# A change to a kernel

A Trainium2 kernel in raw Bass. Each change is traced through the code before it is run; then its result is given, and at the end why.

## The inputs

From the reference program:

~~~python
D_MODEL = 1024
BATCH = 1
SEQ = 128
DEPTH = 2
DEC_BATCH = 1
DEC_SEQ = 512
PAST_LEN = 128
GRID_W = 64
H_A = 4
DK_A = 128
DV_A = 128
CONV_K = 3
CHUNK = 64
H_B = 4
DQK_B = 64
DV_B = 2 * DQK_B
H_C = 8
NOPE_C = 128
ROPE_C = 64
V_C = 128
Q_LORA = 384
KV_LORA = 256
D_FF = 2816
N_EXPERTS = 8
TOP_K = 2
D_FF_EXPERT = 1408
ROPE_BASE = 10000.0
Q_BLOCK = 128
EPS = 1e-6
EVEN_IN_SIZES = (H_A * DK_A, H_A * DK_A, H_A * DV_A, H_A * DV_A, H_A, H_A, H_A, H_A,
                 H_B * 2 * DQK_B, H_B * 2 * DQK_B, H_B * DV_B)
EVEN_IN = sum(EVEN_IN_SIZES)
ODD_IN = Q_LORA + KV_LORA + ROPE_C
kernel_name = 'hybrid_deltanet_diffattn_mla_dit_step'
f32 = jnp.float32
~~~

The reference program's inputs, by name, type and shape:

~~~text
x_prompt: float32 [1, 128, 1024]
x_sample: float32 [1, 512, 1024]
state_delta: float32 [1, 1, 2, 4, 128, 128]
cache_diff_k: float32 [1, 1, 4, 128, 128]
cache_diff_v: float32 [1, 1, 4, 128, 128]
cache_mla_ckv: float32 [1, 1, 128, 256]
cache_mla_krope: float32 [1, 1, 128, 64]
c: float32 [1, 1024]
c_ctx: float32 [1024]
mod_w: float32 [2, 1024, 6144]
mod_b: float32 [2, 6144]
norm_mix: float32 [2, 1024]
norm_ffn: float32 [2, 1024]
final_norm: float32 [1024]
ev_w_in: float32 [1, 1024, 3600]
ev_conv_w: float32 [1, 3, 1536]
ev_a_log: float32 [1, 2, 4]
ev_dt_bias: float32 [1, 2, 4]
ev_onorm: float32 [1, 128]
ev_lambda: float32 [1, 4, 64]
ev_subln: float32 [1, 128]
ev_w_out: float32 [1, 1024, 1024]
ffn_w_gu: float32 [1, 1024, 5632]
ffn_w_down: float32 [1, 2816, 1024]
od_w_in: float32 [1, 1024, 704]
od_q_norm: float32 [1, 384]
od_kv_norm: float32 [1, 256]
od_w_uq: float32 [1, 384, 1536]
od_w_ukv: float32 [1, 256, 2048]
od_w_out: float32 [1, 1024, 1024]
moe_router: float32 [1, 1024, 8]
moe_w_gu: float32 [1, 8, 1024, 2816]
moe_w_down: float32 [1, 8, 1408, 1024]
~~~

## The kernel

This version passes the check below. Parts that the changes do not touch are left out, as marked.

~~~python
from contextlib import ExitStack
import numpy as np
import concourse.bass as bass
from concourse import mybir
ALU = mybir.AluOpType
ACT = mybir.ActivationFunctionType
AX = mybir.AxisListType
F32 = mybir.dt.float32
U32 = mybir.dt.uint32
I32 = mybir.dt.int32
F32R = mybir.dt.float32r
P = 128
D = 1024
KD = D // P
MODS = 2 * 6 * D // 256
MOD_FIRST = 2 * D // 256
SEQ, DEC_SEQ, PAST = 128, 512, 128
T = SEQ + DEC_SEQ
NT = T // P
# ... lines 20 to 26 left out
NE = 8
EC = 1408 // P
EP = (EC + 1) // 2
WS = 5
# ... lines 31 to 39 left out
IT = 2 * P
ITEMS = (2 * T + NE * (IT - 1)) // IT
TURNS = max(NE, 2 * T // (P + 1))
I_N, I_BIG, I_SMALL, I_WHERE = ITEMS + 1, ITEMS + 2, ITEMS + 3, ITEMS + 4
LK = 11
X_BACK = 27
C_ID, C_ONE, C_TRI, C_NEG, C_LVL, C_ROT = 0, 128, 256, 512, 768, 768 + LEVELS * 256
C_IOTA = C_ROT + 128
C_EPS = C_IOTA + IT
# ... lines 49 to 52 left out
S_NORM, S_MODB, S_CONV = 0, 40, 136
S_ONORM, S_SUBLN, S_QN, S_KVN, S_DTB, S_ALOG, S_C = 172, 173, 174, 177, 179, 187, 195
S_COLS = S_C + 16
class Ring:
    def __init__(self, slots):
        self.slots, self.used, self.stages = slots, [0] * slots, {}
    def plan(self, stage, each, turns=1):
        per = [(each - s + self.slots - 1) // self.slots for s in range(self.slots)]
        self.stages[stage] = (list(self.used), per, each, turns)
        self.used = [u + turns * p for u, p in zip(self.used, per)]
    def use(self, stage, j, turn=0):
        before, per, _, _ = self.stages[stage]
# ... lines 65 to 68 left out
        self.eng, self.sem, self.n, self.off = eng, sem, 0, 0
# ... lines 70 to 74 left out
    def then(self, ins):
        self.did(ins)
        self.sync()
# ... lines 78 to 100 left out
def program(nc, I, O):
    with ExitStack() as ctx:
        def sb(name, shape, dt=F32):
            return ctx.enter_context(nc.sbuf_tensor(name, shape, dt))
        def sem(name):
            return ctx.enter_context(nc.semaphore(name))
        with ExitStack() as plain:
            cst = plain.enter_context(nc.sbuf_tensor("cst", [P, CST], F32))
            wring = plain.enter_context(nc.sbuf_tensor("wring", [P, WS, WB], F32))
            hT = plain.enter_context(nc.sbuf_tensor("hT", [P, KD, T], F32))
            tmp = plain.enter_context(nc.sbuf_tensor("tmp", [P, KD * T], F32))
            arena = plain.enter_context(nc.sbuf_tensor("arena", [P, 25600], F32))
# ... lines 113 to 118 left out
        expf = sb("expf", [P, 1024])
        xT = sb("xT", [P, KD * T])
        cossin = sb("cossin", [P, 2, DEC_SEQ])
        wsm = sb("wsm", [P, S_COLS])
# ... lines 123 to 127 left out
        modcol = sb("modcol", [P, 12 * 16])
        modA = sb("modA", [P, 4, KD, 2])
        rstd = sb("rstd", [P, T])
        gates_sb = sb("gates_sb", [P, 5 * 16])
        dsm = sb("dsm", [P, 7, 2, NT, H])
        att = sb("att", [P, 16])
        slot_i = att[:, 0:2 * NT].bitcast(I32).rearrange("p (a t) -> p a t", a=2)
# ... lines 135 to 141 stand in the diff
        tokw = dsm[:, 0, :, :, 0]
        ps = ctx.enter_context(nc.psum_tensor("ps", [P, 4, 1024], F32))
        def pair(slot, n=HT):
            return ps[:, slot, :].rearrange("p (b n) -> p b n", b=2)[:, :, 0:n]
        ident, ones = cst[:, C_ID:C_ID + P], cst[:, C_ONE:C_ONE + P]
        tri = [cst[:, C_TRI + d * P:C_TRI + (d + 1) * P] for d in range(2)]
        rot = cst[:, C_ROT:C_ROT + P]
        iota = cst[:, C_IOTA:C_IOTA + IT]
        eps = cst[:, C_EPS:C_EPS + 1]
        cos, sin = cossin[:, 0, :], cossin[:, 1, :]
        def chunks(base, n, width):
            return arena[:, base:base + n * width].rearrange("p (n w) -> p n w", n=n)
# ... lines 154 to 157 left out
        xc = xT[:, :].rearrange("p (k t) -> p k t", k=KD)
# ... lines 159 to 185 left out
        actT = chunks(0, FC, T)
        hhi, hlo = exact(0, NT, D), exact(5120, NT, D)
        whi = [arena_x[:, base:base + WB] for base in (10240, 10240 + WB, 10240 + 2 * WB, 22016, 0, WB)]
        whi_pairs = [exact(10240, 2, WB), exact(9216, 2, 7680)[:, :, 5120:5120 + WB], exact(0, 2, WB)]
        ahi, alo = exact(16384, EC, IT), exact(19200, EC, IT)
        sel = exact(22016, NT, IT)
# ... lines 192 to 198 stand in the diff
                    + [exact(FC * T, 2, T)[:, k, :] for k in range(2)])
        dhi = exact((FC + 2) * T, 4, LK * P)
        eo_hi, eo_lo = exact(0, KD, T), exact(10240, KD, T)
        eo_w = [arena_x[:, base:base + WB] for base in (15360, 15360 + WB, 20480)]
        sg = arena[:, FC * T:(FC + 2) * T].rearrange("p (b t) -> p b t", b=2)
# ... lines 204 to 254 left out
            sem(n) for n in ("eo_hi_ready", "eo_lo_ready", "eo_whi_ready", "eo_wlo_ready"))
        top_ready, top_exp = sem("top_ready"), sem("top_exp")
        hhi_ready, oh_ready, items_ready, sel_ready, silu_ready = (
# ... lines 258 to 266 stand in the diff
            sem(n) for n in ("dhi_ready", "dlo_ready", "lead_ready", "left_ready", "left_pool_ready"))
        ex_hi_ready, ex_lo_ready, ehi_ready, elo_ready = (
            sem(n) for n in ("ex_hi_ready", "ex_lo_ready", "ehi_ready", "elo_ready"))
# ... lines 270 to 277 left out
        kv_out, state_out, mla_out, y_out = (sem(n) for n in ("kv_out", "state_out", "mla_out", "y_out"))
        astep = Steps(nc.scalar, act_step)
        R = Ring(4)
# ... lines 281 to 302 left out
        ITEM = (["gu0"] + [x for p in range(1, EP) for x in (f"gu{p}", f"tr{p - 1}")]
                + ["dn0", f"tr{EP - 1}"] + [f"xt{q}" for q in range(4)] + ["dn1"])
        RT = ["lg", ("ht", 0), "lt", ("ht", 1), "cnt", ("ht", 2), ("ht", 3), ("ht", 4)]
        for stage, each, turns in (
                ("lam", 2, 1), ("norm0", 1, 1), ("mod", 4, MOD_FIRST // 2), ("qkv", 12, 1), ("z", 4, 1), ("gat", 1, 1),
                ("qk", 16, 1), ("l2", 8, 1), ("vb", NT, 1), ("att0", len(plan_b), 1), ("obn", H, 1),
                ("cum", 1, 1), ("tri", len(TRI), 1), ("scan", len(STEP), 1), ("eo", len(EO), 1),
# ... lines 310 to 321 stand in the diff
                return *R_end.use(stage, j, turn), end_full, end_free
            return *R.use(stage, j, turn), ps_full, ps_free
        def filled(last, stage, j, turn=0):
            s, _, written, _ = slot_use(stage, j, turn)
            last.then_inc(written[s], 1)
        def freed(last, stage, j, turn=0):
            s, _, _, free = slot_use(stage, j, turn)
            last.then_inc(free[s], 1)
        def take(stage, j, turn=0):
            s, n, _, free = slot_use(stage, j, turn)
            if not (isinstance(n, int) and n == 0):
                nc.tensor.wait_ge(free[s], n)
            return s
        def full(eng, stage, j, turn=0):
            s, n, written, _ = slot_use(stage, j, turn)
            eng.wait_ge(written[s], n + 1)
            return s
        def done(eng, stage, j, turn=0):
            s, n, _, free = slot_use(stage, j, turn)
            eng.wait_ge(free[s], n + 1)
# ... lines 342 to 366 left out
        def wuse(stage, j, turn=0):
# ... lines 368 to 371 left out
            before = (len(order) - s + WS - 1) // WS if s < WS else 0
            per = (EC + 6 - s + WS) // (WS + 1)
            return s, turn * per + before + j // (WS + 1)
        def block(stage, j, turn=0):
# ... lines 376 to 378 left out
        def load(sync, stage, j, turn=0, expert=0):
            dram, size, each, _, _ = loads[stage]
# ... lines 381 to 399 left out
        def kn_lo(c):
            if c < 6:
                s, _ = wuse("oo", c // 2 % 2, c // 4)
                return wring_x[:, s, c % 2 * TK:(c % 2 + 1) * TK]
            base = (23808, 19968)[c - 6]
            return arena_x[:, base:base + TK]
        def load_stage(sync, stage):
            each, turns = loads[stage][2:4]
            if stage == "mod2":
                sync.wait_ge(rows_zero, 1)
                for half in range(2):
                    a = IT + half * ITEMS * P
                    sync.dma_start(rows_dram[a:a + ITEMS * P, :].rearrange("(m p) c -> p m c", p=P),
                                   spread(zeros, 1, ITEMS)).then_inc(y_out_rows[half], 16)
# ... lines 414 to 446 left out
        def load_moe(sync, j, turn, expert):
            s, n = wuse("moe", j, turn)
            at = ITEM.index
            if j >= WS + 1:
                full(sync, "moe", at(f"gu{(j - WS - 1) // 2}"), turn)
            elif j in (0, 1, 5):
                full(sync, "moe", at("dn0"), turn - 1)
# ... lines 454 to 460 stand in the diff
                half, part = (j - EC) // 3, (j - EC) % 3
                size = wsize(j)
                src = I["w_mdn"][bass.ds(expert * 2 + half, 1), :, part * WB:part * WB + size]
            sync.dma_start(wslot[s][:, 0:size], src.rearrange("a p n -> p (a n)")).then_inc(w_full[s], 16)
        def load_items(sync):
            n = items_of(sync)
            at = ITEM.index
# ... lines 468 to 486 left out
        def store_y(act, half, turn):
            done(act, "moe", ITEM.index(f"dn{half}"), turn)
            act.dma_start(
                rows_dram[bass.ds(turn * IT, IT), half * 512:(half + 1) * 512].rearrange("(m p) c -> p m c", p=P),
                yrow[half]).then_inc(y_out_rows[half], 16)
        def expert_of(sync, item):
            return sync.value_load(item_expert[0:1, bass.ds(item, 1)], min_val=0, max_val=NE - 1)
        def mm(out, lhsT, rhs, first, last):
            return nc.tensor.matmul(out, lhsT, rhs, start=first, stop=last)
        def pe_linear(stage, j, turn, weights, source, n=HT, h_base=None):
# ... lines 497 to 580 left out
        def act_norm(act, n, x_done, meanwhile=lambda: None):
            act.preload_act_table_set(LOG_EXP)
            for k in range(KD):
                x_done(act, k)
                nc.scalar.activation(tc[:, k, :], xc[:, k, :], ACT.Square).then_inc(sq_ready, 1)
            meanwhile()
            s = full(act, f"norm{n}", 0)
            astep.then(nc.scalar.activation(rstd[:, :].rearrange("p (b n) -> p b n", b=2), pair(s), ACT.Ln,
                                            bias=eps, scale=1.0 / D))
            freed(nc.scalar.activation(rstd[:, :], rstd[:, :], ACT.Exp, scale=-0.5), f"norm{n}", 0)
            if n < 4:
                m = (0, 3, 6, 9)[n]
                act.wait_ge(modA_ready, n + 1)
                for k in range(KD):
                    act.wait_ge(hs_ready, 8 * n + k + 1)
                    if n in (1, 2):
                        for a, b, c in SEGS:
                            nc.scalar.activation((fh[0], oi_hi)[n - 1][:, k, a:b], hT[:, k, a:b], ACT.Identity,
                                                 bias=modcol[:, m * 16 + 2 * k + c:m * 16 + 2 * k + c + 1])
                    for a, b, c in SEGS:
                        last = nc.scalar.activation(hT[:, k, a:b], hT[:, k, a:b], ACT.Identity,
                                                    bias=modcol[:, m * 16 + 2 * k + c:m * 16 + 2 * k + c + 1])
                    last.then_inc(h_ready, 1)
        def pe_norm(n):
# ... lines 605 to 607 left out
            parts = single + [summed] if n in (0, 2) else [summed] + single
            for i, (k, sem_, count) in enumerate(parts):
# ... lines 610 to 633 left out
        def act_colsquares(groups):
            i = 0
            for group in groups:
                for src, _, _ in group:
                    nc.scalar.activation(tc[:, i, :], src, ACT.Square).then_inc(cn_sq, 1)
                    i += 1
        def act_colnorm(act, stage, groups, base, scale, squared=False):
            if not squared:
                act_colsquares(groups)
            first = [sum(len(group) for group in groups[:g]) for g in range(len(groups))]
            for four in range(0, len(groups), 4):
                gs = range(four, min(four + 4, len(groups)))
                for g in gs:
                    s = full(act, stage, g)
                    last = nc.scalar.activation(tc[:, first[g], :].rearrange("p (b n) -> p b n", b=2), pair(s), ACT.Ln,
                                                bias=eps, scale=scale[g])
                    if g == gs[-1]:
                        astep.then(last)
                for g in gs:
                    s, _ = R.use(stage, g)
                    nc.scalar.activation(tc[:, first[g], :], tc[:, first[g], :], ACT.Exp, scale=-0.5
                                         ).then_inc(ps_free[s], 1)
        def pe_colnorm(stage, groups, base):
            i = 0
            for g, group in enumerate(groups):
                s = take(stage, g)
                nc.tensor.wait_ge(cn_sq, base + i + len(group))
# ... lines 661 to 724 left out
        def act_ehi(act, n):
# ... lines 726 to 729 left out
            nc.scalar.activation(ehi[n % 3], wring[:, s, :], ACT.Copy).then_inc(ehi_ready, 1)
# ... lines 731 to 740 left out
        def act_even_in(act):
            for k in range(KD):
                act.wait_ge(h_ready, k + 1)
                nc.scalar.activation(h_hi[:, k, :], hT[:, k, :], ACT.Copy).then_inc(ex_hi_ready, 1)
            act_ehi(act, 2)
            act_ehi(act, 3)
            for c in range(12):
# ... lines 748 to 752 left out
                nc.scalar.activation(raw[:, 2 + HT:2 + T], ps[:, s, 512:512 + HT], ACT.Copy).then_inc(ps_free[s], 1)
# ... lines 754 to 766 left out
            nc.scalar.activation(wsm[:, S_ALOG:S_ALOG + 8], wsm[:, S_ALOG:S_ALOG + 8], ACT.Exp).then_inc(gate_e, 1)
            act.wait_ge(gate_e, 1)
            nc.scalar.activation(dsm[:, 2, :, :, :].rearrange("p a t h -> p (a t h)"),
                                 dsm[:, 2, :, :, :].rearrange("p a t h -> p (a t h)"), ACT.Ln,
                                 bias=ones[:, 0:1]).then_inc(gate_l, 1)
            act.wait_ge(qkv_ready, 12)
            act_colsquares(l2_groups)
            for c in range(8):
# ... lines 775 to 778 left out
                nc.scalar.activation(qkraw[:, c % 2, :].rearrange("p (b n) -> p b n", b=2), pair(s), ACT.Copy,
                                     scale=64 ** -0.5 if c < H else 1.0).then_inc(ps_free[s], 1)
        def dve_rope(st, raw_in, dst, s, prompt=True):
# ... lines 782 to 785 left out
        def dve_even_in(dve, st):
# ... lines 787 to 800 left out
            nc.vector.tensor_copy(gates_sb[:, :], ps[:, s, 0:80]).then_inc(ps_free[s], 1)
# ... lines 802 to 830 left out
        def attention(heads, streams, lag, stage, order, scores, values, probs, turned, item_base, first_width, take_out,
# ... lines 832 to 863 left out
                        done(nc.tensor, stage, at[("turn", i, 0)])
# ... lines 865 to 904 left out
            def act(eng):
                for i in range(len(items) + lag):
# ... lines 907 to 913 left out
                    if i >= lag:
                        s = full(eng, stage, at[("turn", i - lag, 0)])
                        w = P if items[i - lag][1] == 0 else T
                        nc.scalar.activation(turned(i - lag)[:, 0:w], ps[:, s, 0:w], ACT.Copy).then_inc(ps_free[s], 1)
# ... lines 918 to 942 left out
        def act_oohi(act, n, part):
# ... lines 944 to 946 left out
            nc.scalar.activation(oohi[n][:, a], wring[:, s, a], ACT.Copy).then_inc(oohi_ready, 1)
# ... lines 948 to 999 left out
        def rows_cleared(eng):
            for half in range(2):
                eng.wait_ge(y_out_rows[half], 16)
        def pool_delta(pool):
# ... lines 1004 to 1017 left out
            nc.gpsimd.tensor_tensor(diag, diag, ident, ALU.add).then_inc(diag_ready, 1)
# ... lines 1019 to 1437 left out
        def act_eo_hi(act, k):
            nc.scalar.activation(eo_hi[:, k, :], hT[:, k, :], ACT.Copy).then_inc(eo_hi_ready, 1)
        def act_eo_heads(act, part):
            done(act, "eo", EO.index(("on", part)))
            for t in NORMED[part]:
                a = slice(t * P, (t + 1) * P)
                nc.scalar.activation(eo_hi[:, 0:H, a], hT[:, 0:H, a], ACT.Copy).then_inc(eo_hi_ready, 1)
# ... lines 1445 to 1456 left out
        def act_eo_whi(act, n):
# ... lines 1458 to 1463 left out
            nc.scalar.activation(eo_w[n % 3], wring[:, s, :], ACT.Copy).then_inc(eo_whi_ready, 1)
# ... lines 1465 to 1477 left out
        def pe_eo_part(s, c, w, h, ks, first=False, stop=False):
# ... lines 1479 to 1593 left out
        def act_fhi(act, j):
# ... lines 1595 to 1598 left out
            nc.scalar.activation(fhi[:, j % 3, :], wring[:, s, :], ACT.Copy).then_inc(fhi_ready, 1)
        def dve_flo(dve, j):
            dve.wait_ge(fhi_ready, j + 1)
            s = wuse("fgu", j)[0]
            nc.vector.tensor_tensor(wring_x[:, s, :], wring[:, s, :], fhi[:, j % 3, :].bitcast(F32), ALU.subtract).then_inc(flo_ready, 1)
# ... lines 1604 to 1607 left out
        def act_early_lead(act, k):
            done(act, "fgu", 2 * k + 1)
            nc.scalar.activation(act_lead[k], actT[:, k, :], ACT.Copy).then_inc(lead_ready, 1)
        def act_lead_parts(act):
# ... lines 1612 to 1615 left out
            for k in LEADS[4:]:
                nc.scalar.activation(act_lead[k], actT[:, k, :], ACT.Copy).then_inc(lead_ready, 1)
# ... lines 1618 to 1622 left out
        def act_dhi(act, b, turn):
# ... lines 1624 to 1627 left out
            nc.scalar.activation(dhi[:, b, :], wslot[s][:, 0:LK * P], ACT.Copy).then_inc(dhi_ready, 1)
        def dve_dlo(dve, b, turn):
            dve.wait_ge(dhi_ready, turn * 4 + dplace(b, turn))
            s = wuse("fdn", b, turn)[0]
            nc.vector.tensor_tensor(wslot_x[s][:, 0:LK * P], wslot[s][:, 0:LK * P], dhi[:, b, :].bitcast(F32),
                                    ALU.subtract).then_inc(dlo_ready, 1)
# ... lines 1634 to 1698 left out
        def pe_oi(s, c, w, h, ks, first=False, stop=False):
# ... lines 1700 to 1704 left out
        def act_oi_w(act, n):
            s, use = wuse("oi", n)
            act.wait_ge(w_full[s], 16 * (use + 1))
            nc.scalar.activation(oi_w[n], wring[:, s, :], ACT.Copy).then_inc(oi_whi_ready, 1)
# ... lines 1709 to 1746 left out
        def pe_up(s, weights, h, n, first=False, stop=False):
# ... lines 1748 to 1806 left out
        def act_odd_in(act):
# ... lines 1808 to 1817 left out
            for k in range(3):
                nc.scalar.activation(cq_hi[:, k, :], cq[:, k, :], ACT.Copy).then_inc(cq_hi_ready, 1)
            act.wait_ge(cn_out, 14)
            act.wait_ge(mla_caches_in, 32)
            for k in range(2):
                nc.scalar.activation(ckv_hi[:, k, :], ckv[:, k, :], ACT.Copy).then_inc(ckv_hi_ready, 1)
        def act_odd_qkv(act):
            scale = 192 ** -0.5
# ... lines 1826 to 1831 left out
            for c in range(4):
# ... lines 1833 to 1835 left out
                nc.scalar.activation(qraw[:, c % 2, :].rearrange("p (b n) -> p b n", b=2), pair(s), ACT.Copy,
                                     scale=scale).then_inc(ps_free[s], 1)
# ... lines 1838 to 1841 left out
        def dve_odd(dve, st):
# ... lines 1843 to 1849 left out
            for c in range(HC):
                dve.wait_ge(qkhi_ready, c + 1)
                s, _ = R.use("uqn", c)
# ... lines 1853 to 1874 left out
            for c in range(HC):
# ... lines 1876 to 1879 left out
                s, _ = R.use("kn", c)
# ... lines 1881 to 1887 left out
        MISC = 4096
        def rows8(k, n=NE):
            return tmp[:, MISC + 64 * k:MISC + 64 * k + NT * n].rearrange("p (t e) -> p t e", e=n)
        rt = gates_sb[:, 0:NT * NE].rearrange("p (t e) -> p t e", e=NE)
# ... lines 1892 to 1894 left out
        cnt, tiles_e, bigs, smalls, to_big, to_small, big1, small1, in_big, in_first, at_small, d_second, d_first, at_second = (
# ... lines 1896 to 1898 left out
        base = rows8(0)
# ... lines 1900 to 1912 left out
            done(nc.tensor, "rt", RT.index("lg"))
# ... lines 1914 to 1934 left out
        def dve_router(dve, st):
            dve.wait_ge(mla_out, 32)
            s = full(dve, "rt", RT.index("lt"))
            freed(nc.vector.tensor_copy(gates_sb[:, 0:NT * NE], ps[:, s, 0:NT * NE]), "rt", RT.index("lt"))
# ... lines 1939 to 1945 left out
            nc.vector.tensor_tensor(tw, top[:, :, 1], top[:, :, 0], ALU.subtract).then_inc(top_ready, 1)
# ... lines 1947 to 1960 left out
            nc.vector.tensor_copy(cnt, ps[:, s, NT * NE:(NT + 1) * NE]).then_inc(ps_free[s], 1)
# ... lines 1962 to 1970 left out
            n_big, n_small = to_big[:, NE - 1:NE], to_small[:, NE - 1:NE]
# ... lines 1972 to 2006 left out
            st.then(nc.vector.tensor_tensor(base, base, pos, ALU.add))
            st.then(nc.vector.tensor_tensor(pos, base, prd, ALU.add))
            for i, o in enumerate((oh1, oh2)):
                st.then(nc.vector.tensor_tensor(prd, pos, o, ALU.mult))
                st.then(nc.vector.tensor_reduce(slot_of[:, i, :], prd, AX.X, ALU.add))
            nc.vector.tensor_copy(slot_i[:, :, :], slot_of[:, :, :]).then_inc(slot_ready, 1)
# ... lines 2013 to 2021 stand in the diff
            nc.vector.tensor_tensor(hlo[:, t, :], ps[:, s, :], hhi[:, t, :].bitcast(F32), ALU.subtract
                                    ).then_inc(ps_free[s], 1)
        def dve_select(st):
            for t in range(NT):
                last = nc.vector.tensor_scalar(sel[:, t, :], iota, slot_of[:, 0, t:t + 1], None, ALU.is_equal)
# ... lines 2027 to 2033 left out
        def act_whi(act, b, i):
            s, n = wuse("moe", b, i)
            act.wait_ge(w_full[s], 16 * (n + 1))
            if b >= WS + 1:
                full(act, "moe", ITEM.index(f"gu{(b - WS - 1) // 2}"), i)
            elif b in (0, 1, 5):
                full(act, "moe", ITEM.index("dn0"), i - 1)
# ... lines 2041 to 2047 stand in the diff
            s, size = wuse("moe", b, i)[0], wsize(b)
            eng.tensor_tensor(wslot_x[s][:, 0:size], wslot[s][:, 0:size], whi[b % 6][:, 0:size].bitcast(F32), ALU.subtract
# ... lines 2050 to 2067 left out
                    done(nc.tensor, "rt", RT.index(("ht", NT - 1)))
# ... lines 2069 to 2087 left out
        def pe_item(i, tiles):
            at = ITEM.index
            def turned(p):
                done(nc.tensor, "moe", at(f"gu{p}"), i)
# ... lines 2092 to 2096 left out
            done(nc.tensor, "moe", at("xt3"), i - 1)
            for p in range(EP):
# ... lines 2099 to 2110 left out
                for m in range(tiles):
                    for k in range(KD):
                        x, a = xpart(0, k)[:, m * P:(m + 1) * P], slice(k * 256, (k + 1) * 256)
                        if len(both) == 2 and p % 3 < 2:
                            first = wuse("moe", both[0], i)[0]
# ... lines 2116 to 2123 left out
            for half in range(2):
# ... lines 2125 to 2127 left out
                for b in range(3):
                    blk, ks = EC + 3 * half + b, range(4 * b, min(4 * b + 4, EC))
                    if half == 0:
                        done(nc.tensor, "moe", at(f"tr{ks[-1] // 2}"), i)
# ... lines 2132 to 2144 left out
                    if half == 1 and b < 2:
                        last.then_inc(w_used, 1)
# ... lines 2147 to 2149 left out
        def pe_turn_x(i):
            nc.tensor.wait_ge(x_rows_in, i * 16 + 16)
            for q in range(4):
                s = take("moe", ITEM.index(f"xt{q}"), i)
                for k in range(2):
                    for m in range(2):
                        last = nc.tensor.transpose(ps[:, s, k * IT + m * P:k * IT + (m + 1) * P],
                                                   xt[:, m, (2 * q + k) * P:(2 * q + k + 1) * P], ident)
                last.then_inc(ps_full[s], 1)
        def pe_moe():
            n = items_of(nc.tensor)
            n_big = nc.tensor.value_load(item_expert[0:1, I_BIG:I_BIG + 1], min_val=0, max_val=TURNS)
# ... lines 2162 to 2174 stand in the diff
                                       ), "rt", RT.index("lg"))
            act.wait_ge(mla_out, 32)
            for t in range(2):
                act_rows(act, t)
        def act_rows(act, t):
            s = full(act, "rt", RT.index(("ht", t)))
            nc.scalar.activation(hhi[:, t, :], ps[:, s, :], ACT.Copy)
            nc.scalar.activation(hrow[t], ps[:, s, :], ACT.Copy).then_inc(hhi_ready, 1)
        def act_moe(act):
# ... lines 2184 to 2190 stand in the diff
            act.preload_act_table(ACT.Silu)
# ... lines 2192 to 2197 stand in the diff
                        if p:
                            done(act, "moe", at(f"gu{p - 1}"), i)
                        else:
                            done(act, "moe", at(f"gu{EP - 1}"), i - 1)
                            act.wait_ge(rows_dma, 16 * 2 * NT)
                        s = full(act, "moe", at(f"gu{p}"), i)
# ... lines 2204 to 2216 left out
                    act_whi(act, EC + 5, i)
                    act_xhi(act, 2, i)
                    act_xhi(act, 3, i)
# ... lines 2220 to 2226 stand in the diff
        def dve_xlo(dve, q, i):
            dve.wait_ge(xhi_ready, i * 4 + (q + 1))
            s, _ = R.use("moe", ITEM.index(f"xt{q}"), i)
            nc.vector.tensor_tensor(xg[:, q, 1, :], ps[:, s, 0:2 * IT], xg[:, q, 0, :].bitcast(F32), ALU.subtract
                                    ).then_inc(ps_free[s], 1)
        def act_ahi(act, p, i):
            s, both = full(act, "moe", ITEM.index(f"tr{p}"), i), blocks_in_pair(p)
            nc.scalar.activation(ahi[:, both[0]:both[-1] + 1, :].rearrange("p j n -> p (j n)"), ps[:, s, 0:len(both) * IT],
                                 ACT.Copy).then_inc(ahi_ready, 1)
# ... lines 2236 to 2241 left out
        def pool_rows(pool):
# ... lines 2243 to 2245 left out
            for t in range(NT):
                for a in range(2):
                    pool.indirect_dma_start(
                        out=rows_dram, out_offset=bass.IndirectOffsetOnAxis(ap=slot_i[:, a, t:t + 1], axis=0),
# ... lines 2250 to 2270 stand in the diff
            dve.wait_ge(y_out_rows[half], i * 16 + 16)
            nc.vector.tensor_copy(yrow[half], ps[:, s, :].rearrange("p (m n) -> p m n", m=2)).then_inc(ps_free[s], 1)
        def dve_moe(dve):
            at = ITEM.index
# ... lines 2275 to 2300 left out
                    dve_xlo(dve, 2, i)
                    dve_xlo(dve, 3, i)
                    dve_y(dve, 1, i)
# ... lines 2304 to 2385 stand in the diff
            sync.dma_start(wsm[:, :], I["wsm"]).then_inc(consts_in, 16)
            sync.dma_start(cst[:, 0:C_COLS], I["cst"]).then_inc(consts_in, 16)
            sync.dma_start(lam_in[:, :], I["lam"]).then_inc(consts_in, 16)
            sync.dma_start(cossin[:, :, :], I["cossin"]).then_inc(consts_in, 16)
# ... lines 2390 to 2397 left out
        def _(pool):
# ... lines 2399 to 2431 left out
        def _(act):
            act.wait_ge(consts_in, 16 * 4)
            nc.scalar.activation(csilu[:, :], wsm[:, S_C:S_C + 16], ACT.Silu).then_inc(csilu_ready, 1)
            for i in range(2):
                s = full(act, "lam", i)
                nc.scalar.activation(lam_e[:, i:i + 1], ps[:, s, 0:1], ACT.Exp).then_inc(ps_free[s], 1)
# ... lines 2438 to 2464 left out
            nc.scalar.activation(tw, tw, ACT.Exp).then_inc(top_exp, 1)
# ... lines 2466 to 2469 left out
        def _(dve):
# ... lines 2471 to 2513 left out
        def _(pe):
# ... lines 2515 to 2534 left out
            att1[0]()
            done(pe, "att1", len(plan_c) - 1)
# ... lines 2537 to 2544 stand in the diff
    from concourse.bass_utils import run_bass_kernel_spmd as _run
    v = {k: _np.asarray(a) for k, a in inputs.items()}
# ... lines 2547 to 2556 left out
    ident = _np.eye(P)
    before = (i[:, None] <= i[None, :]).astype(_np.float64)
# ... lines 2559 to 2574 left out
    half = ROPE // 2
# ... lines 2576 to 2580 left out
    cossin = _np.stack([_np.cos(ang), _np.sin(ang)], axis=1).astype(_np.float32)
# ... lines 2582 to 2636 left out
~~~

## The check

Each version is built for the chip and then run in the instruction-level simulator with its race detector on. The run must end, and the outputs must be finite and agree with the reference within bounds. A version can fail by a data race, a semaphore race, a deadlock, NaN or inf, wrong values, a read of memory that it has not written, or a refusal by the build. The simulator fills memory that was never written with NaN and refuses most reads of bytes that still belong to an earlier tile.

## Change 1, to the kernel above

~~~diff
--- before.py
+++ after.py
@@ -135,7 +135,9 @@
         osd = sb("osd", [P, NT * H])
         item_expert = sb("item_expert", [1, I_WHERE + 2 * TURNS], I32)
         slot_of = sb("slot_of", [P, 2, NT])
-        slot_half = osd[:, :].bitcast(I32).rearrange("p (h a t) -> p h a t", h=2, a=2)
+        slot_main = osd[:, 0:2 * NT].bitcast(I32).rearrange("p (a t) -> p a t", a=2)
+        slot_last, w_main = (gates_sb[:, 40 + 2 * NT * i:40 + 2 * NT * (i + 1)].rearrange("p (a t) -> p a t", a=2)
+                             for i in range(2))
         z_dram, x_dram = (nc.dram_tensor(n, (2, NB, B32 * B32), F32, kind="Internal").ap() for n in ("tri_blocks", "inv_blocks"))
         swap_dram = nc.dram_tensor("swap", (4, 2, ROPE, T), F32, kind="Internal").ap()
         rows_dram = nc.dram_tensor("rows", ((ITEMS + 1) * IT, D), F32, kind="Internal").ap()
@@ -192,7 +194,13 @@
         hrow = [tmp[:, t * D:(t + 1) * D] for t in range(4)] + [expf[:, 0:D]]
         yrow = [tmp[:, h * 1024:(h + 1) * 1024].rearrange("p (m n) -> p m n", m=2) for h in range(2)]
         xt = tmp[:, 2048:4096].rearrange("p (m c) -> p m c", m=2)
-        yg = [chunks(5120, 2 * NT, 512), chunks(0, 2 * NT, 512)]
+        FIN_TILES = (1, 2, 3, 4, 0)
+        ygs = ([arena[:, base:base + D] for base in (5376, 6400, 7424, 8448, 2048, 3072)]
+               + [tmp[:, 4096:5120], hT[:, :, :].rearrange("p k t -> p (k t)")[:, 4096:5120],
+                  cossin[:, :, :].rearrange("p a n -> p (a n)"), expf[:, :]])
+        yg = {t: ygs[2 * m:2 * m + 2] for m, t in enumerate(FIN_TILES)}
+        pick = [chunks(16384 + a * NT * IT, NT, IT) for a in range(2)]
+        last_rows = chunks(4096, 2, T)
         xg = hT_x[:, 0:4096].rearrange("p (q r n) -> p q r n", q=4, r=2)
         act_x = exact(0, FC, T)
         act_lead = ([fh[i][:, k, :] for i in range(2) for k in range(KD)] + [exact(21504, 4, T)[:, k, :] for k in range(4)]
@@ -258,9 +266,9 @@
             sem(n) for n in ("hhi_ready", "oh_ready", "items_ready", "sel_ready", "silu_ready"))
         slot_ready, rows_dma, rows_back, x_rows_in, xhi_ready, w_used = (
             sem(n) for n in ("slot_ready", "rows_dma", "rows_back", "x_rows_in", "xhi_ready", "w_used"))
-        slot_half_ready = sem("slot_half_ready")
+        slot_main_ready, pick_ready = sem("slot_main_ready"), sem("pick_ready")
         y_out_rows = [sem(f"y_out_rows{half}") for half in range(2)]
-        yg_in = [[sem(f"yg_in{half}_{t}") for t in range(NT)] for half in range(2)]
+        yg_in = [sem(f"yg_in{t}") for t in range(NT)]
         ya_ready, yc_ready, fsq_ready, out_ready = (
             sem(n) for n in ("ya_ready", "yc_ready", "fsq_ready", "out_ready"))
         dhi_ready, dlo_ready, lead_ready, left_ready, left_pool_ready = (
@@ -310,12 +318,13 @@
                 ("norm1", 1, 1), ("fgu", 2 * FC, 1), ("fdn", 2, 4),
                 ("norm2", 1, 1), ("oi", 7, 1), ("mlan", 2, 1), ("uqn", HC, 1), ("uqr", 8, 1), ("kn", HC, 1),
                 ("vv", NT + 1, 1), ("att1", len(plan_c), 1), ("oo", 4, 2),
-                ("norm3", 1, 1), ("rt", len(RT), 1), ("moe0", 4, 1),
+                ("norm3", 1, 1), ("rt", len(RT), 1), ("moe0", 4, 1), ("pick", 2, 1),
                 ("moe", len(ITEM), ITEMS)):
             R.plan(stage, each, turns)
         R_end = Ring(4)
-        FIN = [("x", 0, t) for t in range(NT)] + [("x", 1, 0)]
-        FIN += [x for t in range(1, NT) for x in (("x", 1, t), ("n", 1, t - 1))] + [("n", 1, NT - 1)]
+        FIN_GROUPS = ((1, 2), (3, 4), (0,))
+        FIN = [("x", g, half) for g in range(2) for half in range(2)]
+        FIN += [("n", 0), ("x", 2, 0), ("n", 1), ("n", 2)]
         R_end.plan("fin", len(FIN))
         def slot_use(stage, j, turn=0):
             if stage in R_end.stages:
@@ -454,7 +463,7 @@
             elif j == 4:
                 full(sync, "moe", at("dn1"), turn - 1)
             else:
-                sync.wait_ge(w_used, (turn - 1) * 2 + (j - 1))
+                sync.wait_ge(w_used, turn * 2 + (j - 1))
             if j < EC:
                 src, size = I["w_mgu"][bass.ds(expert * EC + j, 1), :, :], WB
             else:
@@ -2013,9 +2022,25 @@
             dve_select(st)
             for t in range(2, NT):
                 dve_hlo(dve, t)
-            for half in range(2):
-                last = nc.vector.tensor_scalar(slot_half[:, half, :, :], slot_of[:, :, :], 2.0, float(half), ALU.mult, ALU.add)
-            last.then_inc(slot_half_ready, 1)
+            dve_pick(dve, st)
+        def dve_pick(dve, st):
+            n_big, n_small = to_big[:, NE - 1:NE], to_small[:, NE - 1:NE]
+            n_sum, first, before = (tmp[:, MISC + 1018 + i:MISC + 1019 + i] for i in range(3))
+            st.then(nc.vector.tensor_tensor(n_sum, n_big, n_small, ALU.add))
+            nc.vector.tensor_scalar(first, n_sum, float(IT), float(-IT), ALU.mult, ALU.add).then_inc(w_used, 2)
+            st.then(nc.vector.tensor_scalar(before, n_sum, float(IT), float(-IT - 1), ALU.mult, ALU.add))
+            nc.vector.scalar_tensor_tensor(w_main, slot_of[:, :, :], first, tokw, ALU.is_lt, ALU.mult)
+            nc.vector.tensor_scalar(slot_main, slot_of[:, :, :], before, None, ALU.min).then_inc(slot_main_ready, 1)
+            st.then(nc.vector.tensor_scalar(slot_last, slot_of[:, :, :], first, None, ALU.subtract))
+            for a in range(2):
+                for t in range(NT):
+                    last = nc.vector.tensor_scalar(pick[a][:, t, :], iota, slot_last[:, a, t:t + 1], tokw[:, a, t:t + 1],
+                                                   ALU.is_equal, ALU.mult)
+            st.then(last)
+            nc.vector.tensor_tensor(pick[0], pick[0], pick[1], ALU.add).then_inc(pick_ready, 1)
+            for m in range(2):
+                s = full(dve, "pick", m)
+                freed(nc.vector.tensor_copy(last_rows[:, m, :], ps[:, s, 0:T]), "pick", m)
         def dve_hlo(dve, t):
             dve.wait_ge(hhi_ready, t + 1)
             s, _ = R.use("rt", RT.index(("ht", t)))
@@ -2041,7 +2066,7 @@
             elif b in (3, 4):
                 full(act, "moe", ITEM.index("dn1"), i - 1)
             elif not isinstance(i, int):
-                act.wait_ge(w_used, (i - 1) * 2 + 1)
+                act.wait_ge(w_used, i * 2 + 1)
             nc.scalar.activation(whi[b % 6][:, 0:wsize(b)], wslot[s][:, 0:wsize(b)], ACT.Copy).then_inc(whi_ready, 1)
         def write_wlo(eng, b, i, ready):
             eng.wait_ge(whi_ready, i * (EC + 6) + (b + 1))
@@ -2162,13 +2187,20 @@
             n_small = nc.tensor.value_load(item_expert[0:1, I_SMALL:I_SMALL + 1], min_val=0, max_val=TURNS)
             pe_gather("moe0", 0, 0)
             done(nc.tensor, "moe0", 3)
+            nc.tensor.wait_ge(pick_ready, 1)
+            for m in range(2):
+                s = take("pick", m)
+                for t in range(NT):
+                    last = nc.tensor.transpose(ps[:, s, t * P:(t + 1) * P], pick[0][:, t, m * P:(m + 1) * P], ident)
+                filled(last, "pick", m)
             with nc.Fori(0, TURNS, engines=(mybir.EngineType.PE,), hint_back_edge=True) as turn:
                 with nc.tensor.If(turn < n_big):
                     pe_item(pe_place(turn), 2)
                 with nc.tensor.If(turn < n_small):
                     pe_item(pe_place(turn + TURNS), 1)
-            for j in range(len(ITEM) - 4, len(ITEM)):
+            for j in range(len(ITEM) - 4, len(ITEM) - 1):
                 done(nc.tensor, "moe", j, n - 1)
+            return n
         def act_logits(act):
             s = full(act, "rt", RT.index("lg"))
             freed(nc.scalar.activation(logT.rearrange("p (b n) -> p b n", b=2), pair(s)[0:NE, :, :], ACT.Copy
@@ -2184,7 +2216,7 @@
             at = ITEM.index
             for t in range(2, NT):
                 act_rows(act, t)
-            for b in range(3):
+            for b in range(2):
                 act_whi(act, b, 0)
             for q in range(4):
                 act_gathered(act, "moe0", q, q, 0)
@@ -2192,6 +2224,7 @@
             n = items_of(act)
             with act.Fori(0, ITEMS) as i:
                 with act.If(i < n):
+                    act_whi(act, 2, i)
                     act_whi(act, 3, i)
                     for p in range(EP):
                         n_u = len(blocks_in_pair(p))
@@ -2220,7 +2253,6 @@
                     for b in range(2):
                         act_whi(act, b, i + 1)
                     store_y(act, 1, i)
-                    act_whi(act, 2, i + 1)
         def act_xhi(act, q, i):
             s = full(act, "moe", ITEM.index(f"xt{q}"), i)
             nc.scalar.activation(xg[:, q, 0, :], ps[:, s, 0:2 * IT], ACT.Copy).then_inc(xhi_ready, 1)
@@ -2250,21 +2282,22 @@
                         in_=hrow[t], in_offset=None).then_inc(rows_dma, 16)
         def pool_moe(pool):
             n = items_of(pool)
-            pool.wait_ge(slot_half_ready, 1)
+            pool.wait_ge(slot_main_ready, 1)
             with pool.Fori(0, ITEMS) as i:
                 with pool.If(i < n):
                     for b in POOLS:
                         write_wlo(pool, b, i, wlo_pool_ready)
             for half in range(2):
-                pool.wait_ge(y_out_rows[half], n * 16 + 16)
-                nc.gpsimd.tensor_tensor(att[:, 12:13], eps, eps, ALU.subtract).then_inc(rows_back, 1)
-                pool.wait_ge(rows_back, half + 1)
-                for t in range(NT):
-                    for a in range(2):
-                        pool.indirect_dma_start(
-                            out=yg[half][:, 2 * t + a, :], out_offset=None, in_=rows_dram.rearrange("r (h c) -> (r h) c", h=2),
-                            in_offset=bass.IndirectOffsetOnAxis(ap=slot_half[:, half, a, t:t + 1], axis=0)
-                            ).then_inc(yg_in[half][t], 16)
+                pool.wait_ge(y_out_rows[half], n * 16)
+            full(pool, "moe", ITEM.index("dn0"), n - 1)
+            nc.gpsimd.tensor_tensor(att[:, 12:13], eps, eps, ALU.subtract).then_inc(rows_back, 1)
+            pool.wait_ge(rows_back, 1)
+            for t in FIN_TILES:
+                for a in range(2):
+                    pool.indirect_dma_start(
+                        out=yg[t][a], out_offset=None, in_=rows_dram,
+                        in_offset=bass.IndirectOffsetOnAxis(ap=slot_main[:, a, t:t + 1], axis=0)
+                        ).then_inc(yg_in[t], 16)
         def dve_y(dve, half, i):
             s = full(dve, "moe", ITEM.index(f"dn{half}"), i)
             dve.wait_ge(rows_dma, 16 * 2 * NT)
@@ -2304,82 +2337,100 @@
         def tile(t):
             return slice(t * P, (t + 1) * P)
         KH = KD // 2
-        def fsq(half, t):
-            base = t % 2 * 512 if half else 2048 + t * 512
-            return tmp[:, base:base + 512].rearrange("p (k c) -> p k c", k=KH)
+        def columns(g):
+            tiles = FIN_GROUPS[g]
+            return slice(tiles[0] * P, (tiles[-1] + 1) * P)
+        def fsq(g):
+            width = len(FIN_GROUPS[g]) * P
+            home = (tmp[:, 2048:4096], arena[:, 0:2048], arena[:, 3072:4096])[g]
+            return home.rearrange("p (k c) -> p k c", k=KD)
+        def parts(g):
+            return [range(half * KH, (half + 1) * KH) for half in range(2)] if g < 2 else [range(KD)]
         def act_fin(act):
             at = FIN.index
-            def weigh(half, t):
-                act.wait_ge(yg_in[half][t], 32)
-                nc.scalar.activation(yg[half][:, 2 * t, :], yg[half][:, 2 * t, :], ACT.Copy, scale=tokw[:, 0, t:t + 1]
-                                     ).then_inc(ya_ready, 1)
-            for half in range(2):
-                weigh(half, 0)
-                weigh(half, 1)
-                for t in range(NT):
-                    done(act, "fin", at(("x", half, t)))
-                    if half and t >= 2:
-                        full(act, "fin", at(("n", 1, t - 2)))
-                    nc.scalar.activation(fsq(half, t), xc[:, half * KH:(half + 1) * KH, tile(t)], ACT.Square
+            for t in FIN_TILES:
+                act.wait_ge(yg_in[t], 32)
+                nc.scalar.activation(yg[t][0], yg[t][0], ACT.Copy, scale=w_main[:, 0, t:t + 1]).then_inc(ya_ready, 1)
+            def squares(g):
+                for half, ks in enumerate(parts(g)):
+                    done(act, "fin", at(("x", g, half)))
+                    nc.scalar.activation(fsq(g)[:, ks[0]:ks[-1] + 1, :], xc[:, ks[0]:ks[-1] + 1, columns(g)], ACT.Square
                                          ).then_inc(fsq_ready, 1)
-                    if t + 2 < NT:
-                        weigh(half, t + 2)
-                    if half:
-                        s = full(act, "fin", at(("n", 1, t)))
-                        astep.then(nc.scalar.activation(rstd[:, tile(t)], ps[:, s, 0:P], ACT.Ln, bias=eps, scale=1.0 / D))
-                        freed(nc.scalar.activation(rstd[:, tile(t)], rstd[:, tile(t)], ACT.Exp, scale=-0.5),
-                              "fin", at(("n", 1, t)))
-        def pe_fin():
-            for what, half, t in FIN:
-                s = take("fin", FIN.index((what, half, t)))
-                if what == "x":
-                    nc.tensor.wait_ge(yc_ready, half * NT + t + 1)
-                    for k in range(KH):
-                        last = nc.tensor.transpose(ps[:, s, k * P:(k + 1) * P], yg[half][:, 2 * t, k * P:(k + 1) * P], ident)
+            def rms(g):
+                s, width = full(act, "fin", at(("n", g))), len(FIN_GROUPS[g]) * P
+                astep.then(nc.scalar.activation(rstd[:, columns(g)], ps[:, s, 0:width], ACT.Ln, bias=eps, scale=1.0 / D))
+                freed(nc.scalar.activation(rstd[:, columns(g)], rstd[:, columns(g)], ACT.Exp, scale=-0.5),
+                      "fin", at(("n", g)))
+            squares(0)
+            rms(0)
+            squares(1)
+            squares(2)
+            rms(1)
+            rms(2)
+        def pe_fin(n):
+            squared = 0
+            for j, what in enumerate(FIN):
+                s, g = take("fin", j), what[1]
+                width = len(FIN_GROUPS[g]) * P
+                if what[0] == "x":
+                    ks = parts(g)[what[2]]
+                    if j == 1:
+                        done(nc.tensor, "moe", ITEM.index("dn1"), n - 1)
+                    per = 512 // width
+                    for k in ks:
+                        out = ps[:, s, (k - ks[0]) * width:(k - ks[0] + 1) * width]
+                        for m in range(2):
+                            mm(out, yrow[k // KH][:, m, k % KH * P:(k % KH + 1) * P], last_rows[:, m, columns(g)],
+                               m == 0 and k % per == 0, False)
+                    for i, t in enumerate(FIN_GROUPS[g]):
+                        nc.tensor.wait_ge(yc_ready, FIN_TILES.index(t) + 1)
+                        for k in ks:
+                            at_ = (k - ks[0]) * width + i * P
+                            last = mm(ps[:, s, at_:at_ + P], yg[t][0][:, k * P:(k + 1) * P], ident, False,
+                                      i == len(FIN_GROUPS[g]) - 1 and k % per == per - 1)
                 else:
-                    for part in range(2):
-                        nc.tensor.wait_ge(fsq_ready, part * NT + t + 1)
-                        for k in range(KH):
-                            last = mm(ps[:, s, 0:P], ones, fsq(part, t)[:, k, :], part + k == 0, part == 1 and k == KH - 1)
-                filled(last, "fin", FIN.index((what, half, t)))
+                    squared += len(parts(g))
+                    nc.tensor.wait_ge(fsq_ready, squared)
+                    for k in range(KD):
+                        last = mm(ps[:, s, 0:width], ones, fsq(g)[:, k, :], k == 0, k == KD - 1)
+                filled(last, "fin", j)
         def dve_fin(dve):
             at = FIN.index
-            def add(half, t):
-                dve.wait_ge(ya_ready, half * NT + t + 1)
-                nc.vector.scalar_tensor_tensor(yg[half][:, 2 * t, :], yg[half][:, 2 * t + 1, :], tokw[:, 1, t:t + 1],
-                                               yg[half][:, 2 * t, :], ALU.mult, ALU.add).then_inc(yc_ready, 1)
-            def scale_out(t):
-                done(dve, "fin", at(("n", 1, t)))
+            for m, t in enumerate(FIN_TILES):
+                dve.wait_ge(ya_ready, m + 1)
+                nc.vector.scalar_tensor_tensor(yg[t][0], yg[t][1], w_main[:, 1, t:t + 1], yg[t][0],
+                                               ALU.mult, ALU.add).then_inc(yc_ready, 1)
+            def residual(g):
+                width, grp = len(FIN_GROUPS[g]) * P, min(FIN_GROUPS[g][0], 1)
+                for half, ks in enumerate(parts(g)):
+                    s = full(dve, "fin", at(("x", g, half)))
+                    for k in ks:
+                        last = nc.vector.scalar_tensor_tensor(
+                            xc[:, k, columns(g)], ps[:, s, (k - ks[0]) * width:(k - ks[0] + 1) * width],
+                            modcol[:, 11 * 16 + 2 * k + grp:11 * 16 + 2 * k + grp + 1], xc[:, k, columns(g)],
+                            ALU.mult, ALU.add)
+                    freed(last, "fin", at(("x", g, half)))
+            def scale_out(g):
+                done(dve, "fin", at(("n", g)))
+                for half in range(len(parts(g))):
+                    done(dve, "fin", at(("x", g, half)))
                 for k in range(KD):
-                    last = nc.vector.scalar_tensor_tensor(hT[:, k, tile(t)], xc[:, k, tile(t)],
-                                                          wsm[:, S_NORM + 32 + k:S_NORM + 33 + k], rstd[:, tile(t)],
+                    last = nc.vector.scalar_tensor_tensor(hT[:, k, columns(g)], xc[:, k, columns(g)],
+                                                          wsm[:, S_NORM + 32 + k:S_NORM + 33 + k], rstd[:, columns(g)],
                                                           ALU.mult, ALU.mult)
                 last.then_inc(out_ready, 1)
-            for half in range(2):
-                add(half, 0)
-                for t in range(NT):
-                    if t + 1 < NT:
-                        add(half, t + 1)
-                    s = full(dve, "fin", at(("x", half, t)))
-                    grp = min(t, 1)
-                    for k in range(KH):
-                        f = half * KH + k
-                        last = nc.vector.scalar_tensor_tensor(
-                            xc[:, f, tile(t)], ps[:, s, k * P:(k + 1) * P],
-                            modcol[:, 11 * 16 + 2 * f + grp:11 * 16 + 2 * f + grp + 1], xc[:, f, tile(t)],
-                            ALU.mult, ALU.add)
-                    freed(last, "fin", at(("x", half, t)))
-                    if half and t:
-                        done(dve, "fin", at(("x", 1, t - 1)))
-                        scale_out(t - 1)
-            done(dve, "fin", at(("x", 1, NT - 1)))
-            scale_out(NT - 1)
+            residual(0)
+            residual(1)
+            scale_out(0)
+            residual(2)
+            scale_out(1)
+            scale_out(2)
         def sync_fin(sync):
             y = O["y"].rearrange("p (k t) -> p k t", k=KD)
-            for t in range(NT):
-                sync.wait_ge(out_ready, t + 1)
-                sync.dma_start(y[:, :, tile(t)], hT[:, :, tile(t)]).then_inc(y_out, 16)
-            sync.wait_ge(y_out, 16 * NT)
+            for g in range(len(FIN_GROUPS)):
+                sync.wait_ge(out_ready, g + 1)
+                sync.dma_start(y[:, :, columns(g)], hT[:, :, columns(g)]).then_inc(y_out, 16)
+            sync.wait_ge(y_out, 16 * len(FIN_GROUPS))
         block_ = ctx.enter_context(nc.Block())
         @block_.sync
         def _(sync):
@@ -2537,8 +2588,8 @@
             pe_oo()
             pe_norm(3)
             pe_router()
-            pe_moe()
-            pe_fin()
+            n = pe_moe()
+            pe_fin(n)
 def kernel(**inputs):
     import numpy as _np
     import concourse.bacc as _bacc
~~~

### Trace

1. The hunks, in order.
 - Names: `slot_half` becomes `slot_main` (osd columns 0:10); `slot_last` and `w_main` take gates_sb 40:60 and 60:80.
 - Buffers: `yg` is ten [P,1024] homes (arena 5376..9472 and 2048..4096, tmp 4096:5120, flat hT 4096:5120, cossin, expf). `pick` is arena 16384..18944, `last_rows` arena 4096..5376.
 - Semaphores: `slot_main_ready`, `pick_ready`, five `yg_in`.
 - Rings: "pick" (2 uses) before "moe"; FIN has 8 entries.
 - `w_used` waits rise by 2; `dve_pick` supplies the 2.
 - PE: pick transposes, shorter tail waits, `n` returned.
 - ACT: `act_whi(act, 2, ...)` moves to the head of the item.
 - Pool: waits `n * 16`, then `full(... "dn0" ..., n - 1)`, then ten whole-row gathers.
 - Finish: rewritten around groups (1,2), (3,4), (0).

2. Does the `w_used` shift agree on all sides? Block 14 (slot 2) and block 15 (slot 3) are marked at `half == 1 and b < 2`. After the DVE's 2, item i-1 brings the count to 2i+1 and 2i+2. Sync waits `turn * 2 + (j - 1)`: 2i+1 for j=2, 2i+2 for j=3. ACT waits `i * 2 + 1` for b=2. At turn 0 ACT's is 1, met by the DVE increment. PE cannot increment earlier, because it waits on `pick_ready`, which the DVE raises later. The counts have one reading each. An increment of 2 on a compute instruction remains: the Trainium skill's overview states compute semaphores step by 1. It speaks of a rule of use, and no printed line shows a refusal; it stays a small doubt.

3. Is the order of `whi_ready` kept? For item 0 ACT does b=0, 1, then 2, 3 in the loop. At the end of item i it does 0, 1 of i+1, then 2, 3 at the next head. `i * (EC + 6) + (b + 1)` still names the same block.

4. Can `dve_pick` deadlock with PE? DVE waits `full(dve, "pick", m)`. PE first needs `done(nc.tensor, "moe0", 3)`. If the DVE freed moe0 only inside `dve_moe`, this would hang. ACT runs `act_gathered(act, "moe0", q, q, 0)`, and `dve_xlo` counts `xhi_ready` from i*4 for "moe" alone, so moe0 appears to be ACT's. The body of `act_gathered` is left out; the printed lines show no DVE part. ACT's wait at item 0 needs only `first`, which depends on ACT's own `act_rows`, issued before any `act_whi`. No cycle is seen.

5. The DVE chain: n_sum is synced, `first` is issued, `before` is issued with `st.then`, and only then are both read. `slot_last` is synced before the pick loop, and the last pick before the addition. Operands are fp32 [P,1] scalars in SBUF starting at partition 0. The bytes 5114..5116 of tmp lie above rows8(15)'s end; the full map is left out.

6. Does `last_rows` hit hhi or hlo? 4096..5120 is hhi tile 4, 5120..5376 hlo tile 0. Their readers are the moe0 gather matmuls and, for hhi tile 4, `dve_hlo` on the DVE. PE completes matmuls in order, and the DVE copy follows `filled(last, "pick", m)`. That overlap is ordered. `pick` overlaps ahi, whose first write follows tr0, after the pick transposes. Whether anything in the item loop writes arena 4096..5376 is not printed; the listed whi, ahi and alo do not.

7. Can the pool gathers start too soon? Zero fill gives 16, each item's store 16. `n * 16` means zeros plus items 0..n-2. Could the last store's partial increments meet it early? `dve_y` of item n-1 waits `i * 16 + 16` = n*16 before yrow is filled, and the store follows that, so no.

8. The last item's store is still in flight beside the gathers. `before` is (n_sum-1)*256-1, so `slot_main` stops one row below that store, in finished rows. 1280 assignments in items of 256 force n to be at least 5, so the index is never negative. Real bytes are disjoint. A detector charging the whole rows_dram to an indirect read would object; the scatters `out=rows_dram`, ten without waits between, suggest it goes by rows, though it is not proof.

9. The homes at gather time: `full("dn0", n-1)` has passed. whi[5] (2048..4096) last serves block 11, in dn0; the wait on `tr5` inside half 0 puts the gate work earlier too. expf is hrow[4], covered by the `rows_dma` waits behind ACT. tmp 4096:5120 holds router scratch, read long before. The region of a sixth weight slot is left out.

10. PE entry to the finish. ITEM has 18 entries: dn0 11, xt0..xt3 13..16, dn1 17. The loop waits for 14, 15, 16, freeing slots 2, 3, 0. Slot 1 holds dn1, waited at j=1 before its first matmul. For j=0, yrow[0] is read: xt2 shares slot 3 with dn0, so its `take` proved dn0 copied. yrow[1] is first read at j=1, after `done(... "dn1" ...)`. This closes.

11. Accumulation flags. Group 0 has width 256, `per` 2: k=0, m=0 starts bank 0; k=1, m=0 finds clear bits and overwrites, as the Trainium skill's PSUM page allows for disjoint columns; k=2 starts bank 1. Then yg times ident adds. Group 2, width 128, `per` 4, starts at k=0 and 4. Sums are right. If the last item is one tile, yrow's m=1 holds stale finite PSUM data, multiplied by zero rows of `last_rows`.

12. Weights: `slot_of < first` times tokw zeroes clamped rows, and pick carries tokw at slot-first for the rest. Each assignment is counted once.

13. FIN slots are 0,1,2,3,0,1,2,3. n0 needs squares 2, n1 4, n2 5. ACT goes squares 0, rms 0, squares 1, squares 2, rms 1, rms 2; DVE residual 0, 1, scale 0, residual 2. residual(2) waits x2, which follows n0 on PE; squares(2) waits residual(2), behind scale_out(0), behind rms(0). fsq(2) over yg[3][1] follows that tile's DVE addition; scale_out over yg[4][1] waits with `done` for `residual`'s increments, which the DVE makes later than the read.

14. No fault follows from the printed lines. The riskiest access is the gather of rows_dram beside the last store, closed by the `ALU.min` against `before`; next come the increment of 2 and unseen occupants of arena 4096..5376. The forecast is a pass.

Verdict before the run: it passes the check (chance of passing: 69 in 100).

### Result

The version failed with a semaphore race.

~~~text
SemaphoreRace: The program ends on core 0 but no engine of the core is ordered after these semaphore increments. Wait for each on core 0 before the program ends (a plain Pool drain also waits for Pool's own DMAs):
  semaphore $198 y_out_rows0: Activation (I-2663) (incremented it to 176)
  semaphore $199 y_out_rows1: Activation (I-2694) (incremented it to 176)
~~~

## Trying a fix

The message says that nothing is ordered after the last increments of `y_out_rows0` and `y_out_rows1`, Activation DMAs that reach 176. The zero fill adds 16 to each semaphore and every item's `store_y` adds 16, so 176 is `n * 16 + 16` with n = 10. The old `pool_moe` waited for exactly that before its gathers. The change lowered the wait to `n * 16`, which counts the stores of items 0 to n-2 only. `dve_y` of the last item also waits for only n*16, and the finish now takes the last item's rows from `yrow`, so nothing waits for its two stores. A repair needs one full-count wait per half. Placing it behind the gathers in `pool_moe`, where `n` is at hand, keeps the early gathers.

~~~diff
--- before.py
+++ after.py
@@ -2299,4 +2299,6 @@
                         in_offset=bass.IndirectOffsetOnAxis(ap=slot_main[:, a, t:t + 1], axis=0)
                         ).then_inc(yg_in[t], 16)
+            for half in range(2):
+                pool.wait_ge(y_out_rows[half], n * 16 + 16)
         def dve_y(dve, half, i):
             s = full(dve, "moe", ITEM.index(f"dn{half}"), i)
~~~

Pool now ends ordered after all eleven increments of 16 on each semaphore. The stores need only DVE copies of `dn0` and `dn1` and ACT's issue, none of which waits for anything behind the new waits, so no cycle arises. The gathers are already issued. The count matches 176 for n = 10. What remains is a values fault in the finish that the early stop hid, or left-out Pool work after `pool_moe`; both look unlikely. Chance of passing: 87 in 100.

The patched version passed the check.

The pass confirms that the missing end-of-program wait was the whole fault that this check saw, and that the finish's values hold; the version was not run on a chip. The patch cures: both final stores are now waited for, behind the gathers, which keep their lower threshold. It gives up no part of the change; Pool only ends later than the last stores. The other printed stores need nothing: `sync_fin` waits for the `y` output in full.

## Why change 1 failed

The rule comes from the message: some engine has to be ordered after every DMA's semaphore increment before the program ends. Before the change Pool's wait ahead of its gathers met it in passing.

Harm on a chip is unclear. No printed finish line reads the last item's rows again or overwrites `yrow`, so `y` is likely safe. But the Trainium skill's DMA page wants a semaphore at 0 at its first DMA use; a late increment might disturb that for a next run.

The trace in hindsight. Steps 7 and 8 held the fact and did not use it. Step 7 says "`n * 16` means zeros plus items 0..n-2", and step 8 "The last item's store is still in flight beside the gathers". Step 7 asked only whether the wait could pass early and step 8 only whether bytes conflict; neither asked who waits for that store at all. Step 14 then let `ALU.min` against `before` close the matter.

No step listed the waits of each DMA semaphore up to the program's end. The diff showed the gap: it removes `pool.wait_ge(y_out_rows[half], n * 16 + 16)`, and the new `sync_fin` ends on `y_out` alone. Step 14's "No fault follows from the printed lines" was false.

Step 1 gives `slot_last` and `w_main` the columns 40:60 and 60:80 of gates_sb; with NT = 5 each is 2 * NT = 10 columns wide, so they take 40:50 and 50:60. Step 5 calls 5114..5116 "bytes"; they are columns of `tmp`. Neither slip bears on the failure. The doubts on the increment of 2 in step 2 and on the gathers beside the last store in step 8 stand in the patched version too, so this check accepts both; for a chip that settles nothing.

To carry over. When a change lowers or removes the last wait on a semaphore that DMAs raise, check that some engine is still ordered after its last increments before the program ends. Comparing the semaphore's final count with the highest value that any engine still waits for shows where to look.
